# How the GpSimd queue loads the fourth slot before the load loop of a masked softmax

A Trainium2 kernel in Tile, reviewed for correctness before it was run.

## The reference

~~~python
import numpy as np
def setup_inputs():
    batch, heads, seq_q, seq_k = 16, 8, 256, 256
    return {
        "x": np.random.randn(batch, heads, seq_q, seq_k).astype(np.float32),
        "lengths": np.random.randint(seq_k // 2, seq_k, size=batch).astype(np.int32),
    }
def reference(x: np.ndarray, lengths: np.ndarray) -> np.ndarray:
    batch, heads, seq_q, seq_k = x.shape
    result = np.zeros_like(x)
    for b in range(batch):
        length = lengths[b]
        masked = x[b, :, :, :length].copy()
        masked = masked - np.max(masked, axis=-1, keepdims=True)
        exp_masked = np.exp(masked)
        result[b, :, :, :length] = exp_masked / np.sum(exp_masked, axis=-1, keepdims=True)
    return result.astype(np.float32)
import numpy as _np_drawn
_drawn = setup_inputs
def setup_inputs():
    _np_drawn.random.seed(256373062)
    return _drawn()
~~~

## The kernel before

This version passed the check below.

~~~python
from contextlib import ExitStack
import concourse.bass as bass
import concourse.tile as tile
from concourse import bass_utils, mybir
from concourse._compat import with_exitstack
F32 = mybir.dt.float32
BF16 = mybir.dt.bfloat16
I32 = mybir.dt.int32
ALU = mybir.AluOpType
AX = mybir.AxisListType.X
EXP = mybir.ActivationFunctionType.Exp
DVE = mybir.EngineType.DVE
ACT = mybir.EngineType.Activation
POOL = mybir.EngineType.Pool
@with_exitstack
def kernel_body(
    ctx: ExitStack,
    tc: tile.TileContext,
    x: bass.AP,
    lengths: bass.AP,
    out: bass.AP,
):
    nc = tc.nc
    P = nc.NUM_PARTITIONS
    batch, heads, seq_q, seq_k = x.shape
    rows = heads * seq_q
    assert rows % P == 0
    nt = rows // P
    half = nt // 2
    quarter = nt // 4
    x_f = x.rearrange("b h q k -> b (h q) k").rearrange("b (p t) k -> b p t k", p=P)
    out_f = out.rearrange("b h q k -> b (h q) k").rearrange("b (p t) k -> b p t k", p=P)
    slots = 8
    ahead = 3
    assert ahead == 3 and slots == 8 and batch == 16
    def batch_of(pos):
        return pos + 1 if pos < ahead else {ahead: 15, 15: 0}.get(pos, pos)
    widths = list(range(160, 248, 8))
    low = widths[0]
    mid = seq_k // 2
    big = 1.0e30
    def parts(b):
        if b == 0:
            cuts = [0, 2, quarter, half, nt]
        elif b < 8:
            cuts = [0, half, half + quarter, nt]
        elif b < 13 or b == batch - 1:
            cuts = [0, half, nt]
        else:
            cuts = [0, nt]
        return [slice(i, j) for i, j in zip(cuts, cuts[1:])]
    pool = ctx.enter_context(tc.tile_pool(name="all", bufs=1))
    psum = ctx.enter_context(tc.tile_pool(name="psum", bufs=1, space=bass.MemoryType.PSUM))
    xt = pool.tile([P, slots, nt, seq_k], F32, name="xt")
    word64 = pool.tile([1, batch], mybir.dt.int64, name="word64")
    word = word64.bitcast(I32)
    len_b = pool.tile([1, batch], BF16, name="len_b")
    ones = pool.tile([1, P], BF16, name="ones")
    len_f = psum.tile([P, batch], F32, name="len_f")
    len_s = pool.tile([P, batch], F32, name="len_s")
    iota_i = pool.tile([P, seq_k], I32, name="iota_i")
    down = pool.tile([P, seq_k], F32, name="down")
    row_sum = pool.tile([P, batch, nt], F32, name="row_sum")
    inv_sum = pool.tile([P, batch, nt], F32, name="inv_sum")
    warm = pool.tile([P, 1], F32, name="warm")
    seed = pool.tile([1, 2], F32, name="seed")
    sum_low, sum_high = 1.0e-15, 1.0e30
    ones_c = pool.tile([P, 1], BF16, name="ones_c")
    ends = pool.tile([P, 3], F32, name="ends")
    bad = pool.tile([P, 3], BF16, name="bad")
    count = psum.tile([1, 3], F32, name="count")
    redo = pool.tile([1, 1], F32, name="redo")
    redo_bits = redo.bitcast(I32)
    neg_max = pool.tile([P, nt], F32, name="neg_max")
    sum_g = pool.tile([P, nt], F32, name="sum_g")
    inv_g = pool.tile([P, nt], F32, name="inv_g")
    sem = lambda n: ctx.enter_context(nc.semaphore(n))
    s_st = [sem("s_st0"), sem("s_st1")]
    with tc.tile_critical(no_gpsimd_drain=True):
        s_word = sem("s_word")
        s_ones = sem("s_ones")
        s_lenb = sem("s_lenb")
        s_lenf = sem("s_lenf")
        s_ld = [sem(f"s_ld{k}") for k in range(ahead + 1)]
        s_sw = [sem("s_sw0"), sem("s_sw1")]
        s_iota = sem("s_iota")
        s_fill = sem("s_fill")
        s_v = sem("s_v")
        s_min = sem("s_min")
        s_exp = sem("s_exp")
        s_out = sem("s_out")
        s_bad = sem("s_bad")
        s_count = sem("s_count")
        s_redo = sem("s_redo")
        g_ld = sem("g_ld")
        g_v = sem("g_v")
        g_exp = sem("g_exp")
        g_out = sem("g_out")
        g_st = sem("g_st")
        def length(engine, at):
            return nc.values_load(
                at,
                engines=[engine],
                skip_runtime_bounds_check_because="compared with constants, never an address",
            )
        nc.scalar.dma_start(out=word64, in_=lengths[None, :]).then_inc(s_word, 16)
        for h in range(2):
            s = slice(h * half, (h + 1) * half)
            nc.sync.dma_start(out=xt[:, 0, s], in_=x_f[batch_of(0), :, s]).then_inc(s_ld[h], 16)
        for b in range(batch):
            s_b = s_st[b % 2]
            for s in parts(b):
                nc.sync.wait_ge(s_out, 2 * b + (s.stop - 1) // half + 1)
                if b == 0 and s.start == 2:
                    nc.sync.wait_ge(s_min, 3)
                if b >= 2 and s.start == 0:
                    nc.sync.wait_ge(s_b, 64 * (b // 2 + 1))
                nc.sync.dma_start(
                    out=out_f[batch_of(b), :, s, :], in_=xt[:, b % slots, s, :]
                ).then_inc(s_b, 16 * (1 if b == 0 else (s.stop - s.start) // quarter))
        nc.sync.wait_ge(s_st[0], 64 * (batch // 2 + 1))
        def pick(v, b, slot, par, ws):
            if len(ws) == 1:
                w = ws[0]
                nc.gpsimd.dma_start(
                    out=xt[:, slot, :, :w], in_=x_n[:, b, :, :w]
                ).then_inc(s_sw[par], 16)
                return
            m = (len(ws) - 1) // 2
            with nc.gpsimd.If(v <= ws[m]):
                pick(v, b, slot, par, ws[: m + 1])
            with nc.gpsimd.Else():
                pick(v, b, slot, par, ws[m + 1 :])
        x_n = x_f.rearrange("b p t c -> p b t c")
        x_g = x_f.rearrange("b p t c -> p b (t c)")
        o_g = out_f.rearrange("b p t c -> p b (t c)")
        nc.gpsimd.iota(
            iota_i, pattern=[[1, seq_k]], base=0, channel_multiplier=0
        ).then_inc(s_iota, 1)
        nc.gpsimd.memset(ones, 1.0).then_inc(s_ones, 1)
        nc.gpsimd.memset(ones_c, 1.0).then_inc(s_ones, 1)
        for par in range(2):
            nc.gpsimd.memset(seed[:, par : par + 1], 0.0).then_inc(s_st[par], 64)
        nc.gpsimd.wait_ge(s_v, 2)
        def fill(b):
            nc.gpsimd.memset(xt[:, b, :, low:], 0.0).then_inc(s_fill, 1)
        fill(ahead)
        for b in range(1, ahead):
            nc.gpsimd.dma_start(out=xt[:, b], in_=x_f[batch_of(b)]).then_inc(s_ld[b + 1], 16)
        nc.gpsimd.wait_ge(s_word, 16)
        nc.gpsimd.wait_ge(s_fill, 1)
        v_len = length(POOL, word[0:1, 30:31])
        pick(v_len, 15, ahead, 1, [160, 176, 192, 200, 208, 216, 224, seq_k])
        for b in range(ahead + 1, slots):
            fill(b)
        nc.gpsimd.wait_ge(s_fill, slots - ahead)
        with nc.Fori(0, batch // 2 - 2, 1, engines=[POOL]) as q:
            for par in range(2):
                n = 2 * q + (ahead + 1 + par)
                b = n % 15 if par == 1 else n
                v_len = length(POOL, word[0:1, bass.ds(2 * b, 1)])
                with nc.gpsimd.If(q >= 1):
                    nc.gpsimd.wait_ge(s_sw[par], 16 * q + 16 * par)
                    nc.gpsimd.wait_ge(s_st[par], 64 * q)
                if par:
                    with nc.gpsimd.Else():
                        nc.gpsimd.wait_ge(s_sw[par], 16)
                pick(v_len, bass.ds(b, 1), bass.ds(n % slots, 1), par, widths + [seq_k])
        nc.tensor.wait_ge(s_ones, 2)
        nc.tensor.wait_ge(s_lenb, 1)
        nc.tensor.matmul(len_f, lhsT=ones, rhs=len_b, start=True, stop=True).then_inc(s_lenf, 1)
        nc.tensor.wait_ge(s_bad, 3)
        nc.tensor.matmul(count, lhsT=ones_c, rhs=bad, start=True, stop=True).then_inc(s_count, 1)
        v = 0
        def step(ins):
            nonlocal v
            v += 1
            ins.then_inc(s_v, 1)
        nc.vector.wait_ge(s_iota, 1)
        step(
            nc.vector.tensor_scalar(
                out=down, in0=iota_i, scalar1=0.5, scalar2=-big, op0=ALU.add, op1=ALU.mult
            )
        )
        nc.vector.wait_ge(s_word, 16)
        nc.vector.tensor_copy(out=len_b, in_=word[:, ::2]).then_inc(s_lenb, 1)
        nc.vector.wait_ge(s_lenf, 1)
        step(
            nc.vector.tensor_scalar(
                out=len_s, in0=len_f, scalar1=big, scalar2=None, op0=ALU.mult
            )
        )
        nc.vector.wait_ge(s_v, v)
        def clip(b, s, lo, hi):
            t = xt[:, b % slots, s, lo:hi]
            return nc.vector.scalar_tensor_tensor(
                out=t,
                in0=down[:, None, lo:hi].to_broadcast([P, s.stop - s.start, hi - lo]),
                scalar=len_s[:, batch_of(b) : batch_of(b) + 1],
                in1=t,
                op0=ALU.add,
                op1=ALU.min,
            )
        def mask(b, s):
            if b == 0:
                nc.vector.wait_ge(s_ld[s.start // half], 16)
            elif b < ahead:
                nc.vector.wait_ge(s_ld[b + 1], 16)
            else:
                nc.vector.wait_ge(s_sw[b % 2], 16 * ((b - 1) // 2))
            clip(b, s, mid, seq_k).then_inc(s_min, 1)
        def divide(b, h):
            s = slice(h * half, (h + 1) * half)
            nc.vector.wait_ge(s_exp, 2 * b + h + 1)
            step(nc.vector.reciprocal(out=inv_sum[:, b, s], in_=row_sum[:, b, s]))
            nc.vector.wait_ge(s_v, v)
            t = xt[:, b % slots, s, :]
            nc.vector.tensor_tensor(
                out=t,
                in0=t,
                in1=inv_sum[:, b, s, None].to_broadcast([P, half, seq_k]),
                op=ALU.mult,
            ).then_inc(s_out, 1)
        mask(0, slice(0, half))
        mask(0, slice(half, nt))
        for b in range(batch):
            first = b != 1
            if first:
                divide(b, 0)
            if b + 1 < batch:
                mask(b + 1, slice(0, nt))
            if not first:
                divide(b, 0)
            divide(b, 1)
        sums = row_sum.rearrange("p b t -> p (b t)")
        checks = (
            (sums, ALU.max, sum_high, ALU.is_gt),
            (sums, ALU.min, sum_low, ALU.is_lt),
            (len_s, ALU.min, mid * big, ALU.is_lt),
        )
        for k, (values, op, _, _) in enumerate(checks):
            step(nc.vector.tensor_reduce(out=ends[:, k : k + 1], in_=values, op=op, axis=AX))
        nc.vector.wait_ge(s_v, v)
        for k, (_, _, edge, op) in enumerate(checks):
            nc.vector.tensor_scalar(
                out=bad[:, k : k + 1],
                in0=ends[:, k : k + 1],
                scalar1=edge,
                scalar2=None,
                op0=op,
            ).then_inc(s_bad, 1)
        nc.vector.wait_ge(s_count, 1)
        nc.vector.tensor_reduce(out=redo, in_=count, op=ALU.add, axis=AX).then_inc(s_redo, 1)
        g_t = xt[:, 0]
        nc.vector.wait_ge(s_redo, 1)
        v_redo = length(DVE, redo_bits[0:1, 0:1])
        with nc.vector.If(v_redo < 1):
            pass
        with nc.vector.Else():
            with nc.Fori(0, batch, 1, engines=[DVE]) as i:
                nc.vector.wait_ge(g_ld, 16 * i + 16)
                nc.vector.scalar_tensor_tensor(
                    out=g_t,
                    in0=down[:, None, :].to_broadcast([P, nt, seq_k]),
                    scalar=len_s[:, bass.ds(i, 1)],
                    in1=g_t,
                    op0=ALU.add,
                    op1=ALU.min,
                ).then_inc(g_v, 1)
                nc.vector.wait_ge(g_v, 3 * i + 1)
                nc.vector.tensor_reduce(
                    out=neg_max, in_=g_t, op=ALU.max, axis=AX, negate=True
                ).then_inc(g_v, 1)
                nc.vector.wait_ge(g_exp, nt * i + nt)
                nc.vector.reciprocal(out=inv_g, in_=sum_g).then_inc(g_v, 1)
                nc.vector.wait_ge(g_v, 3 * i + 3)
                nc.vector.tensor_tensor(
                    out=g_t,
                    in0=g_t,
                    in1=inv_g[:, :, None].to_broadcast([P, nt, seq_k]),
                    op=ALU.mult,
                ).then_inc(g_out, 1)
        nc.scalar.activation(out=warm, in_=nc.const_aps.tensor(0.0, (P, 1), F32), func=EXP)
        x_h = xt.rearrange("p s (h j) c -> p (s h) j c", h=2)
        sum_h = row_sum.rearrange("p b (h j) -> p (b h) j", h=2)
        def rows(at, i):
            for j in range(half):
                e = x_h[:, at, j, :]
                ins = nc.scalar.activation(out=e, in_=e, func=EXP, accum_out=sum_h[:, i, j])
            ins.then_inc(s_exp, 1)
        nc.scalar.wait_ge(s_min, 1)
        rows(slice(0, 1), slice(0, 1))
        with nc.Fori(1, 2 * batch, 1, engines=[ACT]) as i:
            nc.scalar.wait_ge(s_min, i // 2 + 2)
            rows(bass.ds(i % (2 * slots), 1), bass.ds(i, 1))
        nc.scalar.wait_ge(s_redo, 1)
        a_redo = length(ACT, redo_bits[0:1, 0:1])
        with nc.scalar.If(a_redo >= 1):
            for par in range(2):
                nc.scalar.wait_ge(s_st[par], 64 * (batch // 2 + 1))
            with nc.Fori(0, batch, 1, engines=[ACT]) as i:
                nc.scalar.dma_start(out=g_t, in_=x_g[:, bass.ds(i, 1)]).then_inc(g_ld, 16)
                nc.scalar.wait_ge(g_v, 3 * i + 2)
                with nc.Fori(0, nt, 1, engines=[ACT]) as t:
                    e = g_t[:, bass.ds(t, 1), :]
                    nc.scalar.activation(
                        out=e,
                        in_=e,
                        func=EXP,
                        bias=neg_max[:, bass.ds(t, 1)],
                        accum_out=sum_g[:, bass.ds(t, 1)],
                    ).then_inc(g_exp, 1)
                nc.scalar.wait_ge(g_out, i + 1)
                nc.scalar.dma_start(out=o_g[:, bass.ds(i, 1)], in_=g_t).then_inc(g_st, 16)
                nc.scalar.wait_ge(g_st, 16 * i + 16)
    with tc.tile_critical(no_gpsimd_drain=True):
        nc.sync.wait_ge(s_st[1], 64 * (batch // 2 + 1))
_INS = ['x', 'lengths']
_OUTS = [((16, 8, 256, 256), 'float32')]
def kernel(**inputs):
    import numpy as _np
    import concourse.bacc as _bacc
    import concourse.tile as _tile
    from concourse import mybir as _mybir
    from concourse.bass_utils import run_bass_kernel_spmd as _run
    nc = _bacc.Bacc("TRN2", target_bir_lowering=False, num_devices=1)
    arrays, args = {}, []
    for name in _INS:
        a = _np.ascontiguousarray(inputs[name])
        if a.dtype.kind in "iu":
            a = a.astype(_np.int64)
        arrays[f"in_{name}_dram"] = a
        args.append(nc.dram_tensor(f"in_{name}_dram", a.shape, _mybir.dt.from_np(a.dtype), kind="ExternalInput").ap())
    for i, (shape, dtype) in enumerate(_OUTS):
        dt = _mybir.dt.from_np(_np.dtype(dtype))
        args.append(nc.dram_tensor(f"out_{i}_dram", shape, dt, kind="ExternalOutput").ap())
    with _tile.TileContext(nc) as tc:
        kernel_body(tc, *args)
    r = _run(nc, [arrays], core_ids=[0])
    got = tuple(r.results[0][f"out_{i}_dram"] for i in range(len(_OUTS)))
    return got[0]
~~~

## The change

The kernel computes a length-masked softmax over 16 batches, kept in eight SBUF slots, with hand-placed semaphores across five engines. The change replaces the length-dependent load of position 3 (batch 15) with one plain full-width load into slot 3, issued straight after the loads of positions 1 and 2. This removes a register load and a tree of branches from the start of the GpSimd stream. The load still counts 16 on `s_sw[1]`, so the consumers and the loop stay as they were.

~~~diff
--- before.py
+++ after.py
@@ -146,12 +146,9 @@
             nc.gpsimd.memset(xt[:, b, :, low:], 0.0).then_inc(s_fill, 1)
         fill(ahead)
         for b in range(1, ahead):
             nc.gpsimd.dma_start(out=xt[:, b], in_=x_f[batch_of(b)]).then_inc(s_ld[b + 1], 16)
-        nc.gpsimd.wait_ge(s_word, 16)
-        nc.gpsimd.wait_ge(s_fill, 1)
-        v_len = length(POOL, word[0:1, 30:31])
-        pick(v_len, 15, ahead, 1, [160, 176, 192, 200, 208, 216, 224, seq_k])
+        nc.gpsimd.dma_start(out=xt[:, ahead], in_=x_f[batch_of(ahead)]).then_inc(s_sw[1], 16)
         for b in range(ahead + 1, slots):
             fill(b)
         nc.gpsimd.wait_ge(s_fill, slots - ahead)
         with nc.Fori(0, batch // 2 - 2, 1, engines=[POOL]) as q:
~~~

## The check

The check is the build for the chip, then a run in the instruction-level simulator with its race detector on. The run must end, and the outputs must be finite and agree with the reference within bounds. The ways it can end:

A. it passes
B. a data race: two accesses to the same memory (SBUF, PSUM or DRAM) that nothing orders, a PSUM bank conflict among them
C. a semaphore race: a wait that different increments can meet, or an increment or clear that is not ordered with a wait and can change what the wait sees
D. deadlock or hang: instructions wait on each other for ever, whether the build finds the cycle, the simulator stops, or the run times out
E. NaN or inf turns up in an output or on the way
F. wrong values: finite, but they differ from the reference by more than the check allows
G. a read of memory that was never written or still holds another tile's data, or an access out of bounds
H. the build refuses the kernel: no space, an operand or instruction that the hardware rules do not allow, or a check of the builder such as low-precision accumulation
I. the chip stops the program with an error

## The review, before the run

**Slot 3, memset against load (least trusted).** `fill(ahead)` is still in the code. It runs `nc.gpsimd.memset(xt[:, b, :, low:], 0.0).then_inc(s_fill, 1)` with b = 3, and so writes columns 160..255 of all 16 rows in each partition, 1536 fp32 values.

The new `nc.gpsimd.dma_start(out=xt[:, ahead], in_=x_f[batch_of(ahead)])` writes columns 0..255 of the same rows, so the two writes overlap on every byte of the memset. The old code placed `nc.gpsimd.wait_ge(s_fill, 1)` between them, and the change deletes it.

Between the memset and the new DMA there are now only two other `dma_start` calls, for slots 1 and 2, and neither waits on anything. The next wait on `s_fill` is `wait_ge(s_fill, slots - ahead)`, which comes after the DMA has been issued.

Program order on the Pool queue does not close this. The Trainium skill's GPSIMD Engine Reference says that consecutive Pool instructions are no barrier between the Q7 cores, and that completion gates only what waits on the instruction's semaphore. Descriptors come from a pair of cores, and the SDMA engines then write through ports of their own.

In time the memset (a microsecond or two) will probably finish first behind two 2 MiB loads, so the values would likely be right. A race detector judges ordering, though, and there is none here. If the zeros did land late, they would overwrite real x in columns 160 up to the length.

The rest of the kernel follows the same rule. It waits on an engine's own semaphore before dependent work (`nc.vector.wait_ge(s_v, v)`), and it waits for all five fills before the loop's DMAs.

**`word` on Pool.** The direct `wait_ge(s_word, 16)` is gone, yet the loop still reads `word`. Pool has already passed `wait_ge(s_v, 2)`. The second `s_v` step is `len_s`, which follows `s_lenf`, the matmul, `s_lenb`, and the DVE copy of `word` made after DVE's own `s_word` wait. The read is ordered transitively.

**`s_sw[1]` counts.** The new load gives 16, the same as the old pick. The loop has six trips. At q = 0, par = 1, the Else branch waits for 16; at q ≥ 1 the wait is 16q + 16, and 16 + 16q have been issued by then. DVE waits 16·((b−1)//2), which is 16 for b = 3 and 112 for b = 15; the total is 16 + 96 = 112. Safe.

**`s_fill` counts.** Fills 3, 4, 5, 6 and 7 give five, and the wait wants 5. No hang.

**`s_st`, `s_ld`, `s_min`, `s_exp`, `s_out`.** Untouched by the change.

**Readers of slot 3.** `clip` for b = 3 waits on `s_sw[1]`; ACT follows through `s_min`, and the store through `s_out`. Ordered after the load.

**Slot 3 reuse at position 11.** That pick happens at q = 3, par = 1, and waits `s_st[1]` ≥ 192. This is the 64 seed plus the stores of positions 1 and 3, so the earlier store has landed.

**Values.** `batch_of(3)` is 15, as before. The full load brings real x past the length. `clip` covers 128..255 and makes the masked columns hugely negative, so exp gives 0. The stale columns left for position 11 are finite zeros, just as slots 1 and 2 already leave them.

**Shapes and space.** `xt[:, 3]` and `x_f[15]` are both [128, 16, 256] fp32, contiguous at 16 KiB per partition, the same as the two loads above. No tile or PSUM bank changes.

**Uninitialised reads.** None: all of slot 3 is written before use.

The one suspicion that no line closes is the memset against the DMA.

A 15%, B 79%, C 1%, D 1%, E 0.5%, F 2%, G 0.5%, H 0.5%, I 0.5%

Forecast: B

## The result

The version failed with a data race.

~~~text
RaceCondition: Single-core race (core 0)
WRITE(xt_61) without proper synchronization with prior op WRITE(xt_61) which is Pool instruction #11, but this WRITE is only synchronized with Pool instructions through #8. The current op is SDMA packets on SWDGE queue 0 (qPoolDynamic) engines 0,1,2,3,4,5,6,7,8,9,10,11,12,13,14,15 (#2 on engine 0).
Prior Instruction I-186 :  PL Memset wait:S[s_v]>=2 out=[dt.float32@xt_61_set+12448:[[32768, 128], [256, 16], [1, 96]]] mode=Const constant=0  update:S[s_fill]++1
Current Instruction I-189 :  PL DMACopy out=[dt.float32@xt_61_set+12288:[[32768, 128], [1, 4096]]] in=[dt.float32@in_x_dram_set+7864320:[[4096, 128], [1, 4096]]] queue=qPoolDynamic mode=Copy oob_is_err=True cce_op=AluOpType.bypass single_packet=False ant_dge_precooked=False  update:S[s_sw1]+=16
~~~

## The repair

A later version passed the same check. Against the failing version:

~~~diff
--- before.py
+++ after.py
@@ -31,10 +31,10 @@
     x_f = x.rearrange("b h q k -> b (h q) k").rearrange("b (p t) k -> b p t k", p=P)
     out_f = out.rearrange("b h q k -> b (h q) k").rearrange("b (p t) k -> b p t k", p=P)
     slots = 8
-    ahead = 3
-    assert ahead == 3 and slots == 8 and batch == 16
+    ahead = 4
+    assert ahead == 4 and slots == 8 and batch == 16
     def batch_of(pos):
-        return pos + 1 if pos < ahead else {ahead: 15, 15: 0}.get(pos, pos)
+        return pos + 1 if pos < ahead - 1 else {ahead - 1: 15, 15: 0}.get(pos, pos)
     widths = list(range(160, 248, 8))
     low = widths[0]
     mid = seq_k // 2
@@ -147,21 +147,18 @@
         fill(ahead)
         for b in range(1, ahead):
             nc.gpsimd.dma_start(out=xt[:, b], in_=x_f[batch_of(b)]).then_inc(s_ld[b + 1], 16)
-        nc.gpsimd.dma_start(out=xt[:, ahead], in_=x_f[batch_of(ahead)]).then_inc(s_sw[1], 16)
+        nc.gpsimd.wait_ge(s_word, 16)
         for b in range(ahead + 1, slots):
             fill(b)
         nc.gpsimd.wait_ge(s_fill, slots - ahead)
         with nc.Fori(0, batch // 2 - 2, 1, engines=[POOL]) as q:
             for par in range(2):
-                n = 2 * q + (ahead + 1 + par)
+                n = 2 * q + (ahead + par)
                 b = n % 15 if par == 1 else n
                 v_len = length(POOL, word[0:1, bass.ds(2 * b, 1)])
                 with nc.gpsimd.If(q >= 1):
-                    nc.gpsimd.wait_ge(s_sw[par], 16 * q + 16 * par)
+                    nc.gpsimd.wait_ge(s_sw[par], 16 * q)
                     nc.gpsimd.wait_ge(s_st[par], 64 * q)
-                if par:
-                    with nc.gpsimd.Else():
-                        nc.gpsimd.wait_ge(s_sw[par], 16)
                 pick(v_len, bass.ds(b, 1), bass.ds(n % slots, 1), par, widths + [seq_k])
         nc.tensor.wait_ge(s_ones, 2)
         nc.tensor.wait_ge(s_lenb, 1)
@@ -204,7 +201,7 @@
             elif b < ahead:
                 nc.vector.wait_ge(s_ld[b + 1], 16)
             else:
-                nc.vector.wait_ge(s_sw[b % 2], 16 * ((b - 1) // 2))
+                nc.vector.wait_ge(s_sw[b % 2], 16 * ((b - ahead) // 2 + 1))
             clip(b, s, mid, seq_k).then_inc(s_min, 1)
         def divide(b, h):
             s = slice(h * half, (h + 1) * half)
~~~

## Which parts matter

Each of these was run through the same check:

- only the part of the repair at lines 150 to 150 (from `nc.gpsimd.dma_start(out=xt[:, ahead], in_=x_f[batch_of(ahead)]).then_i`) of the failing version: deadlocked ("DeadlockException: Deadlock detected! / simulate(): machine quiescent with 19 timeline(s) still parked — deadlock: /   core 0 I-105: parked on SemWait { wait: SyncWait { sync_type: semaphore, id: 117, ant_name: Some("s_out"), wait_mode: sem_ge_imm, wait_value: Some(6), wait_reg: None }, receive_overhead_ns: 0 }")
- the repair without its part at lines 34 to 37 (from `ahead = 3`) of the failing version: deadlocked ("DeadlockException: Deadlock detected! / simulate(): machine quiescent with 19 timeline(s) still parked — deadlock: /   core 0 I-1216: parked on DeviceAcquire { device: Engine { engine: PE, component: WAIT_STAGE }, role: OTHER, parts: DeviceParts { mask: 65535, mode: 0 } }")
- the repair without its part at lines 156 to 156 (from `n = 2 * q + (ahead + 1 + par)`) of the failing version: read memory that it had not written, or went out of bounds ("RuntimeError: Attempt to read data for sbuf tensor xt_61 (id: 6) accessed memory that's partially uninitialized")
- the repair without its part at lines 160 to 164 (from `nc.gpsimd.wait_ge(s_sw[par], 16 * q + 16 * par)`) of the failing version: deadlocked ("DeadlockException: Deadlock detected! / simulate(): machine quiescent with 19 timeline(s) still parked — deadlock: /   core 0 I-119: parked on SemWait { wait: SyncWait { sync_type: semaphore, id: 118, ant_name: Some("s_out"), wait_mode: sem_ge_imm, wait_value: Some(10), wait_reg: None }, receive_overhead_ns: 0 }")
- the repair without its part at lines 207 to 207 (from `nc.vector.wait_ge(s_sw[b % 2], 16 * ((b - 1) // 2))`) of the failing version: deadlocked ("DeadlockException: Deadlock detected! / simulate(): machine quiescent with 19 timeline(s) still parked — deadlock: /   core 0 I-1242: parked on DeviceAcquire { device: Engine { engine: PE, component: WAIT_STAGE }, role: OTHER, parts: DeviceParts { mask: 65535, mode: 0 } }")
- only the part of the repair at lines 34 to 37 (from `ahead = 3`) of the failing version: failed with a data race, as before

## Why

**The fault.** Two writers of slot 3 have no ordering between them. `fill(ahead)`, with `ahead = 3`, issues `nc.gpsimd.memset(xt[:, b, :, low:], 0.0).then_inc(s_fill, 1)`. After the loads of slots 1 and 2, the changed line loads `xt[:, ahead]` whole. The change deleted `nc.gpsimd.wait_ge(s_fill, 1)`, and the next wait on `s_fill` stands after the new DMA.

**The message.** A slot is 16·256 = 4096 elements, so slot 3 begins at 12288, the DMA's offset. The memset begins at 12288 + 160 = 12448, with 16 rows of 96. The source offset 7864320 is 15·524288, batch 15. The DMA therefore covers every byte of the memset. The tool says the write is synchronized with Pool only through #8, while the memset is #11. Which instruction is #8 is not printed.

**What cures it.** Two parts act together. With `ahead = 4`, slot 3 becomes the third trip of the plain load loop, on `s_ld[4]`, and `fill` covers slots 4 to 7 only. Replacing the DMA line removes the load that would otherwise hit `fill(ahead)` again. Neither is enough alone:
- Lines 34–37 alone still race. By the code the same pair of writes moves to slot 4; that message is not printed.
- Line 150 alone deadlocks, because slot 3's load and its 16 on `s_sw[1]` are gone. On Pool, the `Else` wait for 16 at q = 0 stands before the par = 1 pick, the only increment left. On DVE, `mask(3)` stands before `divide(2, 1)` and waits for the same 16. `s_out` stops at 5, and the store waiting for 6 is parked, as printed.

Together they remove the race: slot 3 has no memset left to race with. Slots 4 to 7 keep theirs, ordered before the loop's loads by `wait_ge(s_fill, slots - ahead)`, now 4 against four fills.

**Bookkeeping that follows.** The lines in the first three entries do not remove the race, but the repair fails without each of them.
- Line 156 keeps n at 2q + 4 + par. Without it n starts at 5 and slot 4 gets no load. The clip of position 4 would read columns 128..159, below the memset's 160, which fits "partially uninitialized". The reading instruction is not printed.
- Lines 160–164: `s_sw[1]` has lost its extra 16, so the old `Else` wait at q = 0 comes before the only increment that could meet it. `mask(5)` then blocks ahead of `divide(4, 1)`, `s_out` stops at 9, and the store waiting for 10 is parked, as printed.
- Line 207: the old formula asks 112 of `s_sw[1]` at b = 15, but six trips give 96. The line printed for this run names only a PE wait stage, so this arithmetic is consistent with the run but not shown by it.
- The repair without lines 34–37 also asks 112 of 96 at b = 15. There too only a PE wait stage is printed.

**Not settled.** Whether the new `nc.gpsimd.wait_ge(s_word, 16)` is needed was not run by itself. By the code, `s_v >= 2` already follows DVE's `s_word` wait through `s_lenb` and `s_lenf`.

A smaller repair, not run, is to put `nc.gpsimd.wait_ge(s_fill, 1)` back before the DMA. The passing version had that wait between the same memset and its load of slot 3. Another, also not run, is to drop slot 3's fill and lower the fill wait to 4.

## On a chip

Whether this pair harms on a chip is not shown: the Trainium skill's GPSIMD Engine Reference says Pool instructions in a row are no barrier between the Q7 cores, but what it describes is a Pool instruction that reads partitions a different core wrote, not a DMA issued after a memset. The two 2 MiB loads issued in between probably make late zeros unlikely in time, but they order nothing, and neither a timing nor a chip run is shown.

## The review in hindsight

The review named the fault and chose the right letter. The deciding step was to keep `fill(ahead)` in view although the diff shows it only as context, and to ask what replaced the deleted `wait_ge(s_fill, 1)`: "neither waits on anything". It then kept likely timing apart from ordering, which separates B from A and F.

Its `s_sw[1]` count (112 issued, 112 awaited) agrees with the arithmetic behind the later deadlocks, and its `s_fill` count (five against five) holds by the code.

One side remark is wrong. It says the stale columns left for position 11 "are finite zeros". By then slot 3 holds the stored result of position 3, so columns between the new load's width and batch 15's length may hold nonzero probabilities. They are finite, and `clip` over 128..255 masks them, so the conclusion stands, but the stated reason does not.

## What to carry to other kernels

When a wait is deleted along with the code that seemed to need it, list every pair of accesses it ordered, including a fill or memset that stays behind as unchanged context. A memset and a later DMA from the same Pool queue that touch the same bytes need between them a wait that depends on the memset's completion, or an explicit drain; program order is not enough. When a load moves to another semaphore, recount every wait on both semaphores, and the slots that the loop loads, over all trips: in the runs above, leaving out line 156, lines 160–164 or line 207 of this repair ended in a deadlock or a read of unwritten memory.
